# A change to a kernel

A Trainium2 kernel in raw Bass. Each change is traced through the code before it is run; then its result is given, and at the end why.

## The inputs

From the reference program:

~~~python
D_MODEL = 1024
BATCH = 1
SEQ = 512
DEPTH = 2
HG_HEADS = 4
HG_DK = 128
HG_DV = 128
HG_WIDTH = HG_HEADS * HG_DK
HG_CHUNK = 64
AT_HEADS = 8
AT_KV_HEADS = 2
AT_HEAD_DIM = 64
AT_WIDTH = AT_HEADS * AT_HEAD_DIM
AT_KV_WIDTH = AT_KV_HEADS * AT_HEAD_DIM
WINDOW = 128
ATT_BLOCK = 128
N_BRANCH = 2
D_FF = 2816
N_NORMS = 6
EPS = 1e-6
IN_SIZES = (HG_WIDTH, HG_WIDTH, HG_WIDTH, HG_WIDTH,
            AT_WIDTH, AT_KV_WIDTH, AT_KV_WIDTH, D_MODEL, D_MODEL)
D_IN = sum(IN_SIZES)
IN_SPLITS = tuple(int(v) for v in np.cumsum(IN_SIZES)[:-1])
D_BRANCH = 512
D_MIX = 3 * D_BRANCH
A_HEADS = 4
A_QK_DIM = 64
A_V_DIM = 2 * A_QK_DIM
A_QK_COLS = A_HEADS * 2 * A_QK_DIM
A_V_COLS = A_HEADS * A_V_DIM
B_HEADS = 4
B_QK_DIM = 64
B_V_DIM = 128
B_QK_COLS = B_HEADS * B_QK_DIM
B_V_COLS = B_HEADS * B_V_DIM
RET_CHUNK = 128
ROPE_BASE = 10000.0
C_GROUPS = 4
C_GROUP_DIM = D_BRANCH // C_GROUPS
POOL_WINDOWS = (2, 4, 8, 16)
NUM_BUCKETS = 32
MAX_DISTANCE = 128
Q_BLOCK = 128
def setup_inputs(seed=0):
    out = dict(first_inputs(seed))
    for name, value in second_inputs(seed + 1).items():
        if name != "x":
            out[name + "_2"] = value
    return out
def setup_inputs(seed=0):
    import zlib
    import numpy as np
    out = dict(_drawn_inputs(seed))
    spreads = {}
    factors = {'attn_sinks': 2.673, 'diff_subln_w_2': 5.914, 'pool_scale_2': 2.741, 'rel_bias_2': 5.241}
    for name, (base, spread) in spreads.items():
        noise = np.random.default_rng([zlib.crc32(name.encode()), seed]).standard_normal(out[name].shape)
        drawn = base * np.exp(spread * noise) if base else spread * noise
        out[name] = __import__('jax').numpy.asarray(drawn.astype(out[name].dtype))
    for name, factor in factors.items():
        out[name] = (out[name] * factor).astype(out[name].dtype)
    return out
~~~

## The kernel

This version passes the check below. Parts that the changes do not touch are left out, as marked.

~~~python
from contextlib import ExitStack, contextmanager
import numpy as np
import concourse.bass as bass
from concourse import mybir
F32 = mybir.dt.float32
F16 = mybir.dt.float16
I8 = mybir.dt.int8
ALU = mybir.AluOpType
ACT = mybir.ActivationFunctionType
AX = mybir.AxisListType
P = 128
T = 512
D = 1024
KD = D // P
DEPTH = 2
FF = 2816
KF = FF // P
EPS = 1e-6
NB = T // P
HG_HEADS = 4
LEVELS = (64, 32, 16, 8, 4, 2, 1)
AT_HEADS = 8
WSCALE = 1024.0
ASCALE = 64.0
DS = 1.0 / (WSCALE * ASCALE)
N_CONST = 16 * 2
SLOT = 2048
C_GN2, C_GN4, C_GNEXT, C_HG, C_SINK, C_LB, C_OMLB, NP1 = 0, 8, 16, 24, 25, 33, 37, 41
K_DIST, K_COS, K_SIN, K_REL, K_EDGE, NK = 0, 256, 768, 1280, 2176, 2240
C_NEXT2, C_SUBLN, C_PSCALE, C_LAMI, C_OMLAMI, C_DECAY, C_DL, NP2 = 0, 8, 9, 13, 14, 15, 23, 279
A_HEADS = B_HEADS = 4
# ... lines 32 to 38 stand in the diff
HT = T // 2
# ... lines 40 to 48 stand in the diff
MIX2_COL = dict(aq=0, ak=512, av=1024, ag=1536, bq=2048, bk=2304, bv=2560, bg=3072, cu=3584, cg=4096)
MIX2_UNITS = len(MIX2_ORDER)
MIX2_SLOTS = consecutive((0, 0, 0, 1) + (2,) * 14)
RET_SLOT, POOL_SLOT = 19, 28
POOL_ORDER = (0, 2, 3, 1)
RET_ORDER = ((0, 1, 2, 3), (0, 2, 3, 1))
DOWN = (3, 3, 4, 4, 4, 4)
DOWN_FIRST = (0, 3, 6, 10, 14, 18)
# ... lines 57 to 70 stand in the diff
            lev_pre=32, lev_exp=32, lev_done=32, off_done=4, o_done=4, o_ss=4, o_rt=4, o_rc=4, o_rb=4, sc_done=8, mx_ready=8, ex_done=8, pt_done=8,
            at_done=8, at_hi=8, s_clear=1, g_ready=2, lev_ready=32, lev_taken=32, off_taken=4, o_sq=4, o_ready=4, at_ready=8, p_ready=8, pt_ready=8, m_ready=8)
PER2 = dict(split=24, land0=32 * 12, land1=32 * 12, hi_split=24, unit_done=23, evac=MIX2_DVE, evac_a=MIX2_ACT, pre_act=2, act_done=2, y_park=4, y_done=4,
            dec_pre=4, dec_done=4, sc_done=16, mx_ready=16, ex_done=16, p_ready=16, pt_done=16,
            pt_ready=16, o_rc=8, o_done=8, o_sq=8, o_ss=8, o_rt=8, o_rb=8, o_cp=8, m_ready=12, rot_ready=2, rot_land=64, dup_land=32, ret_done=16, ret_ready=16, pw_land=16,
            pool_sum=1, pool_in=4, pool_done=4, pool_free=1, x_ready=4, rx=4, xn_ready=4, tp_done=8, hh_ready=8, h_ready=8)
SET_UP = dict(pre_act=PER1["pre_act"] + 1, act_done=PER1["act_done"] + 1)
LAST2 = dict(hi_split=21, land0=32 * 10, land1=32 * 11, gp_land=16)
class Tally:
    def __init__(self, **start):
        self.base, self.n, self.l, self.per, self.j, self.jper = dict(start), {}, 0, {}, 0, {}
    def next(self, name, by=1):
        self.n[name] = self.n.get(name, 0) + by
        return self.now(name)
    def now(self, name):
        v = self.base.get(name, 0) + self.n.get(name, 0)
        if self.per.get(name):
            v = self.l * self.per[name] + v
        if self.jper.get(name):
            v = self.j * self.jper[name] + v
        return v
    def at(self, name, count):
        return self.now(name) - self.n.get(name, 0) + count
# ... lines 94 to 105 left out
    def steps(self, reg, count, per):
        start = dict(self.n)
# ... lines 108 to 113 left out
def attn_steps(quarter):
    return [(step, at.index(quarter)) for step, at in sorted(enumerate(ATTN_STEPS), reverse=True) if quarter in at]
def build_program(nc, a, out):
    with ExitStack() as ctx:
# ... lines 118 to 144 left out
        arena = sb("arena", [P, 26048])
# ... lines 146 to 164 left out
        hq, hk, hG, hV, hgs = f32(0, 4, T), f32(8, 4, T), f32(16, 4, T), f32(24, NB, T), f32(32, 4, T)
        aq, ak, av = f32(40, 4, T), f32(48, T), f32(50.5, NB, P)
# ... lines 167 to 199 left out
        land = [sem("land0"), sem("land1")]
        hi_split = sem("hi_split")
        split = sem("split")
        unit_done = sem("unit_done")
        evac = sem("evac")
        evac_a = sem("evac_a")
        pre_act = sem("pre_act")
        act_done = sem("act_done")
        a_ready = sem("a_ready")
# ... lines 209 to 281 left out
        def _(sp):
# ... lines 283 to 294 left out
            def slot_free():
                sp.wait_ge(split, t.next("split"))
            def post_gain(src):
                sp.dma_start(gp[:], src).then_inc(gp_land, 16)
            def down_slot(s, src, first, n, cols):
                slot_free()
                half(s, 0, src[:, first:first + 2, cols], 2, HD)
                half(s, 2 * HD, src[:, first + 2:first + n, cols], n - 2, HD)
            def ffn(l, which):
                with sp.Fori(0, KF // 2) as j, t.steps(j, KF // 2, dict(split=2)):
                    for s in range(2):
                        col = bass.ds(j * 256 + s * P, P)
                        slot_free()
                        half(s, 1024, wg[which][l, :, :, col], KD, P)
                        half(s, 0, wu[which][l, :, :, col], KD, P)
                for i in range(12):
                    cols = slice((i // 6) * HD, (i // 6 + 1) * HD)
                    down_slot(i % 2, wd[which][l], DOWN_FIRST[i % 6], DOWN[i % 6], cols)
                    if i == 1:
                        post_gain(a["post_gains"][l, 2 * which])
            for b in range(2):
                sp.dma_start(x[:, b], x_in[:, b]).then_inc(x_land[b], 16)
            for l in range(DEPTH):
                with t.layers(0, PER1, 1):
# ... lines 319 to 325 stand in the diff
                    for n in range(4):
                        slot_free()
                        for e, w in enumerate((w_bh, w_ba)):
                            half(n % 2, e * 1024, w[l, :, :, n * 256:(n + 1) * 256], 4, 256)
                    for n in range(4):
                        down_slot(n % 2, w_out[l], 4 * (n % 2), 4, slice((n // 2) * HD, (n // 2 + 1) * HD))
                        if n == 1:
                            post_gain(a["post_gains"][l, 1])
                    ffn(l, 1)
            for l in range(DEPTH):
                with t.layers(0, PER2, 1):
                    for n, (kind, part) in enumerate(MIX2_ORDER):
                        first = MIX2_COL[kind] + part * 256
                        slot_free()
                        for e in range(2):
                            half(n % 2, e * 1024, w_in2[l, :, 4 * e:4 * e + 4, first:first + 256], 4, 256)
                        if l == 0 and n == 3:
                            sp.wait_ge(spread, 16 * A_HEADS)
                            sp.wait_ge(tp_done, 8 + 24 * DEPTH)
                            for hd in range(A_HEADS):
                                sp.dma_start(toep[:, hd], bass.AP(rel_copies.tensor, hd * P * 2 * T + P - 1, [[2 * T - 1, P], [1, TW]])).then_inc(toep_land, 16)
# ... lines 347 to 357 left out
        def _(pe):
            t = Tally(split=2)
# ... lines 360 to 365 left out
            def unit_ready(banks=True):
                pe.wait_ge(split, t.next("split"))
                if banks:
                    pe.wait_ge(evac, t.next("evac"))
# ... lines 370 to 381 left out
            def turned(banks, src, hf, g):
                if g >= 2:
                    pe.wait_ge(h_ready, t.now("h_ready") + 4 * hf + g - 1)
                for c in (2 * g, 2 * g + 1):
                    for i in range(2):
                        at = (c % 2) * HT + i * P
                        last = nc.tensor.transpose(banks[2 * hf + g % 2][:, at:at + P], src[:, 2 * hf + i, c * P:(c + 1) * P], ident[:])
                last.then_inc(tp_done, 1)
            def first_units(banks, at, old, src, by_unit=False):
                def part(i, g, hf):
                    hcol = slice(hf * HT, (hf + 1) * HT)
# ... lines 393 to 399 left out
                t.next("evac", 2)
                pe.wait_ge(split, t.next("split"))
                if by_unit:
                    for g in range(4):
                        pe.wait_ge(h_ready, base + g + 1)
                        part(0, g, 0)
                for g in range(4):
                    if not by_unit:
                        pe.wait_ge(h_ready, base + g + 1)
                        part(0, g, 0)
                    if g == 0:
                        pe.wait_ge(split, t.next("split"))
                    part(1, g, 0)
# ... lines 413 to 417 left out
                for g in range(4):
                    pe.wait_ge(h_ready, base + 5 + g)
                    last = part(0, g, 1)
                    if g == 0:
                        turned(old, src, 1, 3)
                last.then_inc(unit_done, 1)
                for g in range(4):
                    last = part(1, g, 1)
                last.then_inc(unit_done, 1)
# ... lines 427 to 439 left out
            def tail(banks, src, ks, acc, first, last_layer=False):
# ... lines 441 to 448 left out
                token_part(banks[3], 3, 0, ks[0], acc, first, False).then_inc(unit_done, 1)
# ... lines 450 to 457 left out
            def fast_unit(s, banks):
# ... lines 459 to 461 left out
                def part(ps, weight, moving, first):
# ... lines 463 to 478 left out
                pe.wait_ge(split, t.next("split"))
                pe.wait_ge(evac, t.next("evac"))
                part(alpha, gate_low, low(tok0), True).then_inc(prod, 1)
                part(beta, gate_high, high(tok0), True)
                pe.wait_ge(split_s, t.next("split_s"))
                pe.wait_ge(copied, t.next("copied"))
                part(alpha, s2, mixed(1), False).then_inc(prod, 1)
                part(gamma, s1, mixed(0), True).then_inc(prod, 1)
                pe.wait_ge(copied, t.next("copied"))
                part(alpha, s3, mixed(2), False).then_inc(prod, 1)
                pe.wait_ge(copied, t.next("copied"))
                part(gamma, s4, high(tok1), False)
                pe.wait_ge(copied, t.next("copied"))
                part(alpha, up_high, mixed(3), False).then_inc(unit_done, 1)
            def ffn(banks, old, by_unit=False):
                first_units(banks, up_at, old, xn, by_unit)
                for s in range(2):
                    pe.wait_ge(split, t.next("split"))
                    t.next("evac")
# ... lines 498 to 501 left out
                    last.then_inc(unit_done, 1)
                with pe.Fori(0, FAST // 2) as j, t.steps(j, FAST // 2, dict(split=2, evac=2, split_s=2, copied=8)):
# ... lines 504 to 509 left out
                for i in range(10):
                    unit_ready(banks=False)
                    if i < 6:
                        pe.wait_ge(a_ready, t.now("a_ready") + DOWN_FIRST[i] + DOWN[i])
                    if i in (0, 6):
                        pe.wait_ge(evac, t.now("evac") + (2 if i else 1))
# ... lines 516 to 518 left out
                    last.then_inc(unit_done, 1)
                tail(old, xn, (slot_ks(4), slot_ks(5)), acc, False)
                t.next("a_ready", KF)
# ... lines 522 to 531 left out
            def diag_scores(hd):
                pe.wait_ge(lev_taken, t.next("lev_taken"))
                for b in range(NB):
                    c = slice(b * P, (b + 1) * P)
                    last = nc.tensor.matmul(pm[1][:, c], hk[:, hd, c], hq[:, hd, c], start=True, stop=True)
# ... lines 537 to 561 left out
            def attn_scores(h):
# ... lines 563 to 566 left out
                elif h == 1:
# ... lines 568 to 571 left out
                for c in range(4):
                    r = slice(64 * (c % 2), 64 * (c % 2) + 64)
                    keys = ak if c % 2 == kv else ak_other
                    last = nc.tensor.matmul(pm[2 * kv + c % 2][:, (c // 2) * 256:(c // 2) * 256 + w],
                                            aq[r, 2 * kv + c // 2, n * P:(n + 1) * P], keys[r, (n + 1) * P - w:(n + 1) * P], start=True, stop=True)
# ... lines 577 to 585 left out
            def attn_out(h):
# ... lines 587 to 589 left out
                for c in range(4):
                    r = slice((c % 2) * 64, (c % 2) * 64 + 64)
                    for kb in range(nk):
                        last = nc.tensor.matmul(pm[2 * kv][r, (c // 2) * P:(c // 2 + 1) * P],
                                                av[:, n + 1 - nk + kb, kv * 64:kv * 64 + 64], PT[:, 4 * kv + c, kb * P:(kb + 1) * P],
                                                start=kb == 0, stop=kb == nk - 1)
                last.then_inc(at_done, 1)
            def mixer_slot(q):
                hd, step = divmod(q, 5)
                if step == 0 and 1 <= hd <= HG_HEADS:
                    head_out(hd - 1)
                if step == 1 and 1 <= hd <= HG_HEADS:
                    head_norm()
                if step == 2 and 1 <= hd <= HG_HEADS:
                    head_scale(pm[3])
                if hd < HG_HEADS:
                    if step < 4:
                        level_scores(2 * step)
                    if step < 3:
                        level_scores(2 * step + 1)
                    if step == 3:
                        diag_scores(hd)
                    if step == 4:
                        off_scores(hd)
# ... lines 614 to 624 left out
            def token_unit(s, width, blocks=range(NB)):
                for b in blocks:
                    c = slice(b * P, (b + 1) * P)
                    ps = pu[2 * s + b // 2][:, (b % 2) * 256:(b % 2) * 256 + width]
                    for k in range(KD):
                        at = (k // 4) * 4 * width + (k % 4) * width
                        w1, w2 = w_hi[:, s, at:at + width], w_lo[:, s, at:at + width]
                        last = product(ps, h_hi[:, k, c], h_lo[:, k, c], w1, w2, k == 0, k == KD - 1)
                return last
            def mixer():
                first_v, first_a = t.now("evac") + 2, t.now("evac_a")
                def mix_banks_free(n):
                    by_act, by_dve = evacuated(n - 1, True), evacuated(n - 1, False)
                    if by_act:
                        pe.wait_ge(evac_a, first_a + by_act)
                    if by_dve:
                        pe.wait_ge(evac, first_v + by_dve)
                t.next("evac", MIX_DVE - 2)
                t.next("evac_a", MIX_ACT)
                first_units(set_a, in_at, set_b, xn)
                for n, (kind, _) in list(enumerate(MIX_ORDER))[2:]:
                    s = n % 2
# ... lines 647 to 655 stand in the diff
                            last = col_half(s, i // 2, 256, range(4 * (i % 2), 4 * (i % 2) + 4))
                            if i == 3:
                                last.then_inc(unit_done, 1)
                            if i % 2 and slots:
                                mixer_slot(slots.pop(0))
                            attn(4 * (n - ATTN_UNIT) + i - 1)
                    else:
                        col_half(s, 0, 256)
                        if len(slots) > 1:
                            mixer_slot(slots.pop(0))
                        col_half(s, 1, 256).then_inc(unit_done, 1)
                    for q in slots:
                        mixer_slot(q)
                t.next("o_ready", HG_HEADS)
                branch = (([v[:] for v in ohg_hi], [v[:] for v in ohg_lo], pu),
                          ([oat_hi[:, c] for c in range(4)], [oat_lo[:, c] for c in range(4)], pm))
                def branch_part(n, br, e):
                    s = n % 2
                    r_hi, r_lo, banks = branch[br]
                    for k in range(4):
                        at = br * 1024 + k * 256 + e * P
                        last = product(banks[2 * s + e][:], *weights(s, at), r_hi[k], r_lo[k], k == 0, k == 3)
                    return last
                for quarter, (n, e) in enumerate(((0, 0), (0, 1), (1, 0), (1, 1)), 4 * (MIX_UNITS - ATTN_UNIT) - 1):
                    if e == 0:
                        unit_ready()
                        pe.wait_ge(evac_a, first_a + MIX_ACT - 1 + n)
# ... lines 683 to 686 left out
                for n in range(4):
# ... lines 688 to 692 left out
                    branch_part(n, 1, 1).then_inc(unit_done, 1)
# ... lines 694 to 696 left out
                for i in range(2):
                    unit_ready(banks=False)
                    if i == 0:
                        pe.wait_ge(evac, t.now("evac") + 1)
# ... lines 701 to 704 left out
                    last.then_inc(unit_done, 1)
                pe.wait_ge(evac, t.now("evac") + 2)
# ... lines 707 to 750 left out
            def mixer2_slot(q):
# ... lines 752 to 778 left out
                if 0 <= hd < B_HEADS and step == 1:
                    pe.wait_ge(ret_ready, t.next("ret_ready", NB))
                    if hd % 2 == 0:
                        pe.wait_ge(evac, t.at("evac", 2 + evacuated(MIX2_ORDER.index(("bv", hd // 2)) + 1, False, MIX2_ORDER)))
# ... lines 783 to 794 left out
            def unit_part(kind, s, i):
                if kind in ("av", "bv"):
                    return token_unit(s, 256, (i,))
                return col_half(s, i // 2, 256, range(4 * (i % 2), 4 * (i % 2) + 4))
            def mixer2(l):
                t.next("evac", MIX2_DVE - 2)
                t.next("evac_a", MIX2_ACT)
                first_units((set_a, pu)[l], in_at, (set_b, pm)[l], (xn, xn2)[l])
                begun = []
                for n, (kind, _) in list(enumerate(MIX2_ORDER))[2:]:
                    s = n % 2
                    slots = list(MIX2_SLOTS[n])
                    unit_ready(banks=False)
                    by_act = evacuated(n - 1, True, MIX2_ORDER)
                    if by_act:
                        pe.wait_ge(evac_a, t.at("evac_a", by_act))
                    pe.wait_ge(evac, t.at("evac", 2 + evacuated(n - 1, False, MIX2_ORDER)))
                    starts = slots[0:1] if len(slots) > 1 else [], slots[-1:]
                    for e in range(2):
# ... lines 814 to 818 left out
                        if e:
                            last.then_inc(unit_done, 1)
# ... lines 821 to 828 left out
                for i in range(4):
                    unit_ready(banks=False)
                    if i == 0:
                        pe.wait_ge(evac, t.now("evac") + 2)
                        for unit in range(2):
                            pe.wait_ge(evac_a, t.now("evac_a") - 1 + unit)
# ... lines 835 to 844 left out
                    last.then_inc(unit_done, 1)
# ... lines 846 to 864 left out
            for l in range(DEPTH):
                with t.layers(0, PER1, 1):
# ... lines 867 to 873 left out
        def _(v):
            t = Tally()
            V = nc.vector
            v.sem_inc(split, 2)
            v.sem_inc(evac, 2)
# ... lines 879 to 886 left out
            def set_up():
# ... lines 888 to 894 left out
                V.tensor_tensor(small[:, 8:12], b1, small[:, 0:4], ALU.subtract).then_inc(pre_act, 1)
                v.wait_ge(act_done, t.next("act_done"))
# ... lines 897 to 905 left out
            def lo(s, n=SLOT):
                t.next(f"land{s}", 32)
                v.wait_ge(hi_split, t.next("hi_split"))
                V.scalar_tensor_tensor(out=w_lo[:, s, 0:n], in0=stage[:, s, 0:n], scalar=WSCALE, in1=w_hi[:, s, 0:n],
                                       op0=ALU.mult, op1=ALU.subtract).then_inc(split, 1)
            def lo_first(i):
                t.next(f"land{i}", 32)
                v.wait_ge(hi_split, t.next("hi_split"))
                V.scalar_tensor_tensor(out=first_w[i][1], in0=stage[:, i], scalar=WSCALE, in1=first_w[i][0],
                                       op0=ALU.mult, op1=ALU.subtract).then_inc(split, 1)
# ... lines 916 to 941 left out
            def split_h(banks, hf, g, gain):
                v.wait_ge(hh_ready, t.next("hh_ready"))
                for c in (2 * g, 2 * g + 1):
                    last = V.scalar_tensor_tensor(out=h_lo[:, c, hf * HT:(hf + 1) * HT], in0=banks[2 * hf + g % 2][:, (c % 2) * HT:(c % 2 + 1) * HT],
                                                  scalar=gain[:, c:c + 1], in1=h_hi[:, c, hf * HT:(hf + 1) * HT], op0=ALU.mult, op1=ALU.subtract)
# ... lines 947 to 965 left out
            def normed(dst, bank, scale=1.0):
                return V.tensor_scalar(dst, bank, DS * scale, None, ALU.mult)
            def plain_evac(banks, f, s):
                t.next("unit_done")
                v.wait_ge(act_done, t.next("act_done"))
                V.scalar_tensor_tensor(out=tb[:, s], in0=banks[2 * s + 1][:], scalar=DS * ASCALE, in1=tc[:, s], op0=ALU.mult, op1=ALU.mult).then_inc(evac, 1)
# ... lines 972 to 974 left out
                V.tensor_tensor(a_lo[:, f], tb[:, s].unsqueeze(1), a_hi[:, f], ALU.subtract).then_inc(a_ready, 1)
# ... lines 976 to 1011 left out
            def low_direct(s):
                v.wait_ge(hi_split, t.next("hi_split"))
                V.scalar_tensor_tensor(out=w_lo[:, s, 512:], in0=stage[:, s, 512:], scalar=WSCALE, in1=w_hi[:, s, 512:],
                                       op0=ALU.mult, op1=ALU.subtract).then_inc(split, 1)
# ... lines 1016 to 1022 left out
            def gate_second(s, banks):
                v.wait_ge(unit_done, t.next("unit_done"))
                V.tensor_tensor(ta[:, s, HT:], sc[:, 4 * s + 1], banks[2][:, 0:HT], ALU.add).then_inc(pre_act, 1)
# ... lines 1026 to 1031 left out
            def gated(s, banks):
                v.wait_ge(act_done, t.next("act_done"))
                V.scalar_tensor_tensor(out=tb[:, s, 0:HT], in0=banks[0][:, 0:HT], scalar=DS * ASCALE, in1=tc[:, s, 0:HT], op0=ALU.mult, op1=ALU.mult)
                V.scalar_tensor_tensor(out=tb[:, s, HT:], in0=sc[:, 4 * s + 2], scalar=DS * ASCALE, in1=tc[:, s, HT:],
                                       op0=ALU.mult, op1=ALU.mult).then_inc(evac, 1)
            def gated_low(s, f):
                v.wait_ge(ah_ready, t.next("ah_ready"))
                V.tensor_tensor(a_lo[:, f], tb[:, s].unsqueeze(1), a_hi[:, f], ALU.subtract).then_inc(a_ready, 1)
# ... lines 1040 to 1044 left out
            def ffn(banks, old, gain, layer=None):
# ... lines 1046 to 1069 left out
                with v.Fori(0, FAST // 2 - 1) as j, t.steps(j, FAST // 2 - 1, dict(unit_done=2, land0=32, land1=32, act_done=2, hi_split=2, copied=8,
# ... lines 1071 to 1084 left out
                for i in range(10):
                    t.next("unit_done")
# ... lines 1087 to 1089 left out
                t.next("unit_done")
# ... lines 1091 to 1096 left out
            def decayed(p):
# ... lines 1098 to 1100 left out
                q, k = hq[:, hd], hk[:, hd]
# ... lines 1102 to 1117 left out
                        return w.rearrange("p (n u l) -> p n u l", u=2, l=LEVELS[i])[:, :, 1]
                    n = P // (2 * LEVELS[i])
                    V.copy_predicated(S[:, :, 0:P].rearrange("p b (n u l) -> p b n u l", u=2, l=LEVELS[i])[:, :, :, 1],
                                      late(mask[:, i]).unsqueeze(1).to_broadcast([P, NB, n, LEVELS[i]]),
                                      pm[i % 2][:, 0:T // 2].rearrange("p (b n l) -> p b n l", b=NB, l=LEVELS[i])).then_inc(lev_taken, 1)
                else:
                    V.copy_predicated(S[:, :, 0:P], mask[:, i].unsqueeze(1).to_broadcast([P, NB, P]),
                                      pm[i % 2][:].rearrange("p (b c) -> p b c", b=NB)).then_inc(lev_taken, 1)
            def levels(*ps):
                for p in ps:
                    if p + 2 < 8 * HG_HEADS:
                        decayed(p + 2)
                v.drain()
                for p in ps:
                    hd, i = divmod(p, 8)
                    if i == 0 and hd:
                        v.wait_ge(o_done, t.next("o_done"))
                    if i < len(LEVELS):
                        merge(i)
            def invert_head():
# ... lines 1138 to 1143 stand in the diff
                V.tensor_tensor(tc[:, 0], tc[:, 0], hgs[:, hd], ALU.mult)
                v.drain()
                V.tensor_copy(ohg_hi[hd], tc[:, 0])
                v.drain()
                V.tensor_tensor(ohg_lo[hd], tc[:, 0], ohg_hi[hd], ALU.subtract).then_inc(o_ready, 1)
            def attn_softmax(h):
                n, kv = divmod(h, 2)
                w = P if n == 0 else 2 * P
                mine, mx, neg, sink = (slice(at + 4 * kv, at + 4 * kv + 4) for at in (0, 0, 8, 16))
                v.wait_ge(sc_done, t.next("sc_done"))
                for c in range(4):
                    ps = pm[2 * kv + c % 2][:, (c // 2) * 256:(c // 2) * 256 + w]
                    V.scalar_tensor_tensor(out=L[:, 4 * kv + c, 0:w], in0=cst[:, K_DIST + 2 * P - w:K_DIST + 2 * P],
                                           scalar=-2.0 ** -(4 * kv + c + 1.0), in1=ps, op0=ALU.mult, op1=ALU.add)
                v.drain()
                V.reduce_max(small[:, mx], L[:, mine, 0:w], AX.X)
                v.drain()
                sinks = lp[:, C_SINK + 4 * kv:C_SINK + 4 * kv + 4]
                V.tensor_tensor(small[:, mx], small[:, mx], sinks, ALU.max)
                v.drain()
# ... lines 1164 to 1184 left out
            def mixer_slot(q, unit_work=None):
                hd, step = divmod(q, 5)
                if hd < HG_HEADS:
                    if step < 3:
                        levels(hd * 8 + 2 * step, hd * 8 + 2 * step + 1)
                    elif step == 3:
                        levels(hd * 8 + 6)
                        merge(7)
                    else:
                        levels(hd * 8 + 7)
                    if unit_work:
                        unit_work()
                if step == 1 and 1 <= hd <= HG_HEADS:
                    invert_head()
                if step == 2 and 1 <= hd <= HG_HEADS:
                    head_post(hd - 1)
                if unit_work and hd >= HG_HEADS:
                    unit_work()
# ... lines 1203 to 1208 left out
            def mixer():
                first_a = t.now("evac_a")
                lo(1)
                def unit_work(n):
                    kind, part = MIX_ORDER[n]
                    s = n % 2
                    banks = set_a[2 * s:2 * s + 2] if n < 2 else pu[2 * s:2 * s + 2]
                    if n == 2:
                        v.drain()
                    if n and evacuated(n, True) > evacuated(n - 1, True):
                        v.wait_ge(evac_a, first_a + evacuated(n, True))
                    if n == 2:
                        first_levels()
                    if kind in ACT_KINDS:
                        t.next("unit_done")
                    else:
                        v.wait_ge(unit_done, t.next("unit_done"))
                    if kind in ("hi", "av"):
                        w = P if kind == "av" else 256
                        for b in range(NB):
                            dst = av[:, b] if kind == "av" else hV[:, b, part * 256:(part + 1) * 256]
                            last = normed(dst, banks[b // 2][:, (b % 2) * 256:(b % 2) * 256 + w])
                        last.then_inc(evac, 1)
# ... lines 1232 to 1238 stand in the diff
                        v.wait_ge(evac_a, first_a + evacuated(n + 1, True))
                        for e in range(2):
                            c = 2 * part + e
                            V.tensor_scalar(ta[:, e], tb[:, e], lp[:, C_OMLB + c:C_OMLB + c + 1], lp[:, C_LB + c:C_LB + c + 1], ALU.mult, ALU.add)
                            V.tensor_scalar(hk[:, c], tc[:, e], lp[:, C_OMLB + c:C_OMLB + c + 1], None, ALU.mult)
                        v.drain()
                        V.tensor_scalar(ta[:], ta[:], 2.0 ** -64, None, ALU.max).then_inc(pre_act, 1)
                        v.wait_ge(act_done, t.next("act_done"))
                        for e in range(2):
                            for b in range(NB):
                                last = V.tensor_tensor_scan(hG[:, 2 * part + e, b * P:(b + 1) * P], ones[:], tb[:, e, b * P:(b + 1) * P], 0.0, ALU.mult, ALU.add)
                        last.then_inc(g_ready, 1)
                for n in range(ATTN_UNIT):
                    slots = list(MIX_SLOTS[n])
                    for q in slots[:-1]:
                        mixer_slot(q)
                    if slots:
                        mixer_slot(slots[-1], lambda: unit_work(n))
                    else:
                        unit_work(n)
                first_slot, second_slot = MIX_SLOTS[ATTN_UNIT]
                mixer_slot(first_slot)
                attn_softmax(0)
                attn_probs(0)
                mixer_slot(second_slot)
                attn_softmax(1)
                attn_low(0)
                unit_work(ATTN_UNIT)
# ... lines 1267 to 1269 left out
                unit_work(ATTN_UNIT + 1)
# ... lines 1271 to 1274 left out
                unit_work(ATTN_UNIT + 2)
# ... lines 1276 to 1280 left out
                unit_work(ATTN_UNIT + 3)
# ... lines 1282 to 1284 left out
                unit_work(ATTN_UNIT + 4)
# ... lines 1286 to 1288 left out
                unit_work(ATTN_UNIT + 5)
# ... lines 1290 to 1292 left out
                t.next("evac_a", MIX_ACT)
                v.wait_ge(evac_a, first_a + MIX_ACT)
                for n in range(4):
                    s = n % 2
                    v.wait_ge(unit_done, t.next("unit_done"))
# ... lines 1298 to 1301 left out
                    last.then_inc(evac, 1)
# ... lines 1303 to 1315 left out
                for n in range(2):
                    t.next("unit_done")
                    lo(n)
                park(set_a, 1.0)
                t.next("unit_done")
                turn(set_b, xn, post, lp[:, C_GN4:C_GN4 + KD])
            pending = []
            def settle():
                if pending:
                    v.wait_ge(evac_a, t.at("evac_a", pending.pop()))
            def layer_scalars():
# ... lines 1327 to 1332 left out
                V.reduce_sum(small[:, 8:10], prod, AX.X).then_inc(pre_act, 1)
                v.wait_ge(act_done, t.next("act_done"))
# ... lines 1335 to 1337 left out
                V.tensor_scalar(small[:, 24:32], small[:, 16:24], 1.0, None, ALU.subtract).then_inc(pre_act, 1)
# ... lines 1339 to 1346 left out
                v.wait_ge(act_done, t.next("act_done"))
# ... lines 1348 to 1402 left out
            def mixer2_slot(q, between):
# ... lines 1404 to 1433 left out
                if 0 < hd <= B_HEADS and step == 1:
                    v.wait_ge(evac_a, t.at("evac_a", evacuated(MIX2_ORDER.index(("bg", (hd - 1) // 2)) + 1, True, MIX2_ORDER)))
# ... lines 1436 to 1443 left out
            def pool_post():
                for gr in POOL_ORDER:
                    v.drain()
                    v.wait_ge(evac_a, t.at("evac_a", evacuated(MIX2_ORDER.index(("cg", gr // 2)) + 1, True, MIX2_ORDER)))
# ... lines 1448 to 1451 left out
            def evacuate2(l, n):
                kind, part = MIX2_ORDER[n]
# ... lines 1454 to 1456 left out
                if kind in ACT_KINDS:
                    t.next("unit_done")
                    pending.append(evacuated(n + 1, True, MIX2_ORDER))
                else:
                    v.wait_ge(unit_done, t.next("unit_done"))
                if kind in ("av", "bv"):
                    dst, first = dV if kind == "av" else bV, part * 256
                    for b in range(NB):
                        last = normed(dst[:, b, first:first + 256], banks[b // 2][:, (b % 2) * 256:(b % 2) * 256 + 256])
                    last.then_inc(evac, 1)
                elif kind in ("aq", "bk"):
                    for e in range(2):
                        dst = bk[:, e] if kind == "bk" else daq[:, 2 * part + e]
                        last = normed(dst, banks[e][:], 0.125)
                    last.then_inc(evac, 1)
                    if kind == "bk":
                        v.drain().then_inc(rot_ready, 1)
                elif kind not in ACT_KINDS:
                    for e in range(2):
                        if kind == "ak":
                            dst = dak[:, 2 * part + e]
                        elif kind == "bq":
                            dst = bq[:, e]
                        else:
                            dst = cu[:, 2 * part + e, PAD:PAD + T]
                        last = normed(dst, banks[e][:])
                    last.then_inc(evac, 1)
            def mixer2(l):
# ... lines 1485 to 1488 left out
                for n in range(2, MIX2_UNITS):
                    slots = list(MIX2_SLOTS[n])
# ... lines 1491 to 1495 left out
                    if len(slots) > 1:
                        mixer2_slot(slots.pop(0), low)
                    else:
                        low()
                    if slots:
                        mixer2_slot(slots[0], evacuate)
# ... lines 1502 to 1506 left out
                t.next("evac_a", MIX2_ACT)
                for i in range(4):
                    v.wait_ge(unit_done, t.next("unit_done"))
# ... lines 1510 to 1513 left out
                t.next("unit_done")
# ... lines 1515 to 1546 left out
            for l in range(DEPTH):
                with t.layers(0, dict(PER1, **({} if l else SET_UP)), 1):
# ... lines 1549 to 1552 left out
            for l in range(DEPTH):
                with t.layers(0, dict(PER2, **LAST2) if l else PER2, 1):
# ... lines 1555 to 1559 left out
        def _(s_):
            t = Tally(evac=2)
            A = nc.scalar
            def hi(s, n=SLOT):
                s_.wait_ge(land[s], t.next(f"land{s}", 32))
                s_.wait_ge(unit_done, t.next("unit_done"))
                A.activation(w_hi[:, s, 0:n], stage[:, s, 0:n], ACT.Copy, scale=WSCALE).then_inc(hi_split, 1)
            def hi_after_tail():
                s_.wait_ge(land[1], t.next("land1", 32))
                A.activation(w_hi[:, 1], stage[:, 1], ACT.Copy, scale=WSCALE).then_inc(hi_split, 1)
            def hi_first(i):
                s_.wait_ge(land[i], t.next(f"land{i}", 32))
                A.activation(first_w[i][0], stage[:, i], ACT.Copy, scale=WSCALE).then_inc(hi_split, 1)
            def act(out_, in_, func, scale=1.0):
                s_.wait_ge(pre_act, t.next("pre_act"))
                A.activation(out_, in_, func, scale=scale).then_inc(act_done, 1)
# ... lines 1576 to 1596 left out
            def split_h(banks, hf, g, gain):
                s_.wait_ge(tp_done, t.next("tp_done"))
                for c in (2 * g, 2 * g + 1):
                    last = A.activation(h_hi[:, c, hf * HT:(hf + 1) * HT], banks[2 * hf + g % 2][:, (c % 2) * HT:(c % 2 + 1) * HT],
                                        ACT.Copy, scale=gain[:, c:c + 1])
                last.then_inc(hh_ready, 1)
            def turn(banks, gain, q=None):
# ... lines 1604 to 1620 left out
                hi(0)
                for g in range(4):
                    split_h(banks, 1, g, gain)
            def ffn(banks, old, gain, set_up=False):
                def gate_act(of, s):
                    s_.wait_ge(unit_done, t.next("unit_done"))
                    A.activation(tc[:, s], of[2 * s][:], ACT.Silu, scale=DS).then_inc(act_done, 1)
# ... lines 1628 to 1640 left out
                def silu(s):
                    s_.wait_ge(pre_act, t.next("pre_act"))
                    A.activation(tc[:, s], ta[:, s], ACT.Silu, scale=DS).then_inc(act_done, 1)
                def gated_high(s, f):
                    s_.wait_ge(evac, t.next("evac"))
                    A.activation(a_hi[:, f], tb[:, s].unsqueeze(1), ACT.Copy).then_inc(ah_ready, 1)
                def step(s, f, plain=False):
                    alpha, beta, gamma = sets[s]
                    s_.wait_ge(land[1 - s], t.next(f"land{1 - s}", 32))
                    if plain:
                        s_.wait_ge(evac, t.next("evac"))
                        gate_act(old, 1 - s)
                        direct(1 - s, 512, 1280)
                    else:
                        s_.wait_ge(unit_done, t.next("unit_done"))
# ... lines 1656 to 1658 left out
                    direct(1 - s, 1280, 2048).then_inc(hi_split, 1)
# ... lines 1660 to 1672 left out
                s_.wait_ge(evac, t.next("evac"))
                gate_act(old, 0)
                s_.wait_ge(land[0], t.next("land0", 32))
                direct(0, 512, 2048).then_inc(hi_split, 1)
                high_sums(0, 0, 4)
                step(0, None, plain=True)
                t.next("evac", PLAIN - 2)
                with s_.Fori(0, FAST // 2 - 1) as j, t.steps(j, FAST // 2 - 1, dict(unit_done=2, land0=32, land1=32, pre_act=2, prod=8, s_ready=2, evac=2)):
                    step(1, bass.ds(j * 2 + PLAIN, 1))
                    step(0, bass.ds(j * 2 + PLAIN + 1, 1))
                for s in range(2):
                    hi(s, DOWN[s] * HD)
# ... lines 1685 to 1694 left out
                for i in range(10):
                    hi(i % 2, DOWN[(i + 2) % 6] * HD)
# ... lines 1697 to 1715 left out
            def mixer_slot(q):
                hd, step = divmod(q, 5)
                if step == 0 and 1 <= hd <= HG_HEADS:
                    s_.wait_ge(o_done, t.next("o_done"))
                    A.activation(sq[:, 0], pm[2][:], ACT.Square)
                    A.activation(sq[:, 1], pm[2][:], ACT.Copy).then_inc(o_sq, 1)
                if hd < HG_HEADS:
                    for p in ((hd * 8 + 2 * step, hd * 8 + 2 * step + 1) if step < 3 else (hd * 8 + step + 3,)):
                        if step == 4:
                            s_.wait_ge(off_done, t.next("off_done"))
                            A.activation(S[:, 0, P:], pm[2][:, 0:3 * P], ACT.Copy)
                            A.activation(S[:, 1, P:3 * P], pm[3][:, 0:2 * P], ACT.Copy)
                            A.activation(S[:, 2, P:2 * P], pm[3][:, 2 * P:3 * P], ACT.Copy).then_inc(off_taken, 1)
                        if p + AHEAD < 8 * HG_HEADS:
                            decays(p + AHEAD)
                if step == 1 and 1 <= hd <= HG_HEADS:
                    s_.wait_ge(o_ss, t.next("o_ss"))
                    root(r_col[:, NB:], pm[3][:, 0:NB], 1.0 / P).then_inc(o_rt, 1)
# ... lines 1734 to 1753 left out
            def gate(n):
                part = MIX_ORDER[n][1]
                for e in range(2):
                    last = A.activation(gates[:, 2 * part + e], pu[2 * (n % 2) + e][:], ACT.Tanh, scale=0.5 * DS)
                last.then_inc(evac_a, 1)
            def mixer():
                first_v = t.now("evac")
                t.next("evac", MIX_DVE + 4)
                hi_after_tail()
                for n, (kind, part) in enumerate(MIX_ORDER[:ATTN_UNIT]):
# ... lines 1764 to 1767 left out
                    for q in MIX_SLOTS[n][:-1]:
                        mixer_slot(q)
                    if n < 2:
                        s_.wait_ge(unit_done, t.next("unit_done"))
                    else:
                        hi(n % 2)
                    for q in MIX_SLOTS[n][-1:]:
                        mixer_slot(q)
                    if kind == "ak":
                        s_.wait_ge(evac, first_v + evacuated(n + 1, False))
                        for g in range(2):
                            A.dma_start(ak_other[64 * g:64 * g + 64], ak[64 * (g ^ 1):64 * (g ^ 1) + 64]).then_inc(ak_land, 16)
                    if kind == "hf":
# ... lines 1781 to 1783 left out
                        last.then_inc(evac_a, 1)
                        act(tb[:], ta[:], ACT.Ln)
                    elif kind in ("hq", "hg"):
                        for e in range(2):
                            last = A.activation(dict(hq=hq, hg=hgs)[kind][:, 2 * part + e], banks[e][:], ACT.Silu, scale=DS)
                        last.then_inc(evac_a, 1)
                    elif kind == "gate":
                        gate(n)
                for q in MIX_SLOTS[ATTN_UNIT]:
                    mixer_slot(q)
                attn_exp(0)
                hi(0)
                gate(ATTN_UNIT)
# ... lines 1797 to 1800 left out
                hi(1)
                attn_high(1)
                attn_exp(2)
                gate(ATTN_UNIT + 1)
# ... lines 1805 to 1807 left out
                hi(0)
                gate(ATTN_UNIT + 2)
# ... lines 1810 to 1812 left out
                hi(1)
                gate(ATTN_UNIT + 3)
# ... lines 1815 to 1818 left out
                hi(0)
                attn_high(5)
                attn_exp(6)
                gate(ATTN_UNIT + 4)
                attn_taken(6)
                attn_exp(7)
                hi(1)
                attn_high(6)
                gate(ATTN_UNIT + 5)
                attn_taken(7)
                attn_high(7)
                for n in range(4):
                    hi(n % 2)
                root(zero[:, 1:2], ones[:, 0:1], 1.0)
                for n in range(2):
                    hi(n)
# ... lines 1835 to 1876 left out
            def mixer2(l):
                hi_after_tail()
                for n, (kind, part) in enumerate(MIX2_ORDER):
                    if n < 2:
                        t.next("unit_done")
                    else:
                        hi(n % 2)
                    if kind in ACT_KINDS:
                        for e in range(2):
                            last = A.activation(dict(ag=dgs, bg=bgs, cg=cgs)[kind][:, 2 * part + e], pu[2 * (n % 2) + e][:], ACT.Silu, scale=DS)
                        last.then_inc(evac_a, 1)
# ... lines 1888 to 1896 left out
                for i in range(4):
                    hi(i % 2)
                if l < DEPTH - 1:
                    turn(pm, lp2[:, C_NEXT2:C_NEXT2 + KD])
                else:
                    t.next("unit_done")
# ... lines 1903 to 1925 left out
            s_.wait_ge(land[0], t.next("land0", 32))
            A.activation(w_hi[:, 0], stage[:, 0], ACT.Copy, scale=WSCALE).then_inc(hi_split, 1)
            for sem_, dst, src in ((consts, pk1[:], "pk1"), (consts, pk2[:], "pk2"), (cst_land, mask[:], "mask"), (cst_land, cst[:], "cst")):
                A.dma_start(dst, a[src]).then_inc(sem_, 16)
            for l in range(DEPTH):
                with t.layers(0, dict(PER1, **({} if l else SET_UP)), 1):
# ... lines 1932 to 1934 left out
            for l in range(DEPTH):
                with t.layers(0, dict(PER2, **LAST2) if l else PER2, 1):
                    mixer2(l)
        @block.gpsimd
        def _(g):
# ... lines 1940 to 1999 left out
            for l in range(DEPTH):
                with t.layers(0, PER1, 1):
                    h_forms(NB, l == 0)
                    g.wait_ge(unit_done, t.at("unit_done", U_FFN + 1))
                    clear_mixer()
                    recurrence()
                    t.next("unit_done", 2 * U_FFN + U_MIX)
# ... lines 2007 to 2015 left out
            for l in range(DEPTH):
                with t.layers(0, dict(pool_free=1), 1):
# ... lines 2018 to 2084 left out
~~~

## The check

Each version is built for the chip and then run in the instruction-level simulator with its race detector on. The run must end, and the outputs must be finite and agree with the reference within bounds. A version can fail by a data race, a semaphore race, a deadlock, NaN or inf, wrong values, a read of memory that it has not written, or a refusal by the build. The simulator fills memory that was never written with NaN and refuses most reads of bytes that still belong to an earlier tile.

## Change 1, to the kernel above

~~~diff
--- before.py
+++ after.py
@@ -32,7 +32,7 @@
 POOL_WINDOWS = (2, 4, 8, 16)
 PAD = 8
 TW = T + 3 * P
-MIX_ORDER = [("hf", 0), ("hq", 0), ("hf", 1), ("hi", 0), ("hq", 1), ("aq", 0), ("hg", 0), ("aq", 1), ("hi", 1), ("aq", 2), ("hg", 1), ("aq", 3),
+MIX_ORDER = [("hf", 0), ("hq", 0), ("hf", 1), ("hi", 0), ("hq", 1), ("aq", 0), ("hg", 0), ("hi", 1), ("aq", 1), ("hg", 1),
              ("gate", 0), ("ak", 0), ("gate", 1), ("av", 0)] + [("gate", n) for n in range(2, 8)]
 MIX_COL = dict(hq=0, hf=512, hi=1024, hg=1536, aq=2048, ak=2560, av=2688, gate=2816)
 MIX_UNITS = len(MIX_ORDER)
@@ -40,9 +40,9 @@
 HD = D // 2
 def consecutive(counts):
     return [tuple(range(sum(counts[:i]), sum(counts[:i + 1]))) for i in range(len(counts))]
-MIX_SLOTS = consecutive((0, 0, 0, 1, 2, 1, 2, 1, 2, 1, 2, 1, 2, 2, 2, 2, 2, 0, 0, 0, 0, 0))
+MIX_SLOTS = consecutive((0, 0, 0, 1) + (2,) * 11 + (0,) * 5)
 AHEAD = 4
-ATTN_UNIT = 16
+ATTN_UNIT = 14
 ATTN_STEPS = ((0, 3, 5, 8, 11, 14, 17, 20), (3, 6, 9, 12, 15, 18, 21, 24), (4, 7, 10, 13, 16, 19, 22, 25))
 MIX2_ORDER = [("aq", 0), ("ak", 0), ("av", 0), ("aq", 1), ("ak", 1), ("ag", 0), ("av", 1), ("ag", 1), ("cu", 0), ("cu", 1),
               ("bq", 0), ("bk", 0), ("bv", 0), ("bg", 0), ("bv", 1), ("bg", 1), ("cg", 0), ("cg", 1)]
@@ -57,14 +57,14 @@
 OUT2_LATE = (8, 10, 11, 9)
 PLAIN = 4
 FAST = KF - PLAIN
-FFN_SLOTS, MIX_ALL = 22 + 12, 22 + 4 + 4
+FFN_SLOTS, MIX_ALL = 22 + 12, MIX_UNITS + 4 + 4
 U_FFN, U_MIX = FFN_SLOTS - 1, MIX_ALL - 1
 ACT_KINDS = ("hf", "hq", "hg", "gate", "ag", "bg", "cg")
 def evacuated(n, by_act, order=MIX_ORDER):
     return sum((kind in ACT_KINDS) == by_act for kind, _ in order[:n])
 MIX_ACT, MIX_DVE = evacuated(MIX_UNITS, True), evacuated(MIX_UNITS, False)
 MIX2_ACT, MIX2_DVE = evacuated(MIX2_UNITS, True, MIX2_ORDER), evacuated(MIX2_UNITS, False, MIX2_ORDER)
-PER1 = dict(split=98, land0=32 * 49, land1=32 * 49, hi_split=98, unit_done=95, evac=44 + MIX_DVE + 4, evac_a=MIX_ACT, a_ready=44, pre_act=2 + 2 * FAST, act_done=46,
+PER1 = dict(split=96, land0=32 * 48, land1=32 * 48, hi_split=96, unit_done=93, evac=44 + MIX_DVE + 4, evac_a=MIX_ACT, a_ready=44, pre_act=2 + 2 * FAST, act_done=46,
             prod=8 * FAST, copied=8 * FAST, s_ready=2 * FAST, s_split=2 * FAST, split_s=2 * FAST, ah_ready=2 * FAST, tf_ready=8, tf_hi=8, forms_ready=2, wh_ready=6,
             y0_sq=12, y_park=12, y_done=12, y_sq=12, rt=12, ak_land=32, x_ready=12, rx=12, xn_ready=12, tp_done=24, hh_ready=24, h_ready=24,
             bias_ready=3, gp_land=48,
@@ -319,7 +319,7 @@
                     ffn(l, 0)
                     for i, (kind, part) in enumerate(MIX_ORDER):
                         slot_free()
-                        n = P if kind in ("aq", "ak", "av") else 256
+                        n = P if kind in ("ak", "av") else 256
                         first = MIX_COL[kind] + part * n
                         for e in (1, 0):
                             half(i % 2, e * 4 * n, w_in[l, :, 4 * e:4 * e + 4, first:first + n], 4, n)
@@ -647,9 +647,14 @@
                     slots = list(MIX_SLOTS[n])
                     unit_ready(banks=False)
                     mix_banks_free(n)
-                    if kind in ("hi", "av"):
-                        token_unit(s, 256 if kind == "hi" else P).then_inc(unit_done, 1)
-                    elif kind in ("ak", "aq"):
+                    if kind == "hi":
+                        token_unit(s, 256, range(2))
+                        if len(slots) > 1:
+                            mixer_slot(slots.pop(0))
+                        token_unit(s, 256, range(2, NB)).then_inc(unit_done, 1)
+                    elif kind == "av":
+                        token_unit(s, P).then_inc(unit_done, 1)
+                    elif kind == "ak":
                         col_half(s, 0, P).then_inc(unit_done, 1)
                     elif n >= ATTN_UNIT:
                         for i in range(4):
@@ -1138,6 +1143,7 @@
                 v.wait_ge(o_rt, t.next("o_rt"))
                 V.reciprocal(r_col[:, NB:], r_col[:, NB:]).then_inc(o_rc, 1)
             def head_post(hd):
+                v.wait_ge(evac_a, t.at("evac_a", evacuated(MIX_ORDER.index(("hg", hd // 2)) + 1, True)))
                 v.wait_ge(o_rb, t.next("o_rb"))
                 V.scalar_tensor_tensor(out=tc[:, 0], in0=sq[:, 1], scalar=lp[:, C_HG:C_HG + 1], in1=pm[3][:], op0=ALU.mult, op1=ALU.mult)
                 v.drain()
@@ -1232,7 +1238,9 @@
                     elif kind == "ak":
                         normed(ak, banks[0][:]).then_inc(evac, 1)
                     elif kind == "aq":
-                        normed(aq[:, part], banks[0][:], 0.125).then_inc(evac, 1)
+                        for e in range(2):
+                            last = normed(aq[:, 2 * part + e], banks[e][:], 0.125)
+                        last.then_inc(evac, 1)
                     if n >= 2:
                         lo(s)
                     if kind == "hf":
~~~

### Trace

1. Hunks in order.
 - `MIX_ORDER`: four 128-wide `aq` units become two; 22 units become 20; `hi` 1 moves to index 7, `hg` 1 to 9.
 - `MIX_SLOTS`, `ATTN_UNIT`: slots per unit are respread; attention starts at unit 14.
 - `MIX_ALL`, `PER1`: `split` and `hi_split` 96, `land` 32*48, `unit_done` 93; `evac` and `evac_a` follow `MIX_DVE` and `MIX_ACT`.
 - Loader: `aq` loads 256 columns.
 - TensorE: `hi` is cut around a slot; `aq` falls to the generic branch with `pu[2s]`, `pu[2s+1]`.
 - `head_post`: new wait on `evac_a`.
 - VectorE: `aq` evacuates two banks into `aq[:, 2*part+e]`.

2. Order and slot counts. The new list is 0 hf0, 1 hq0, 2 hf1, 3 hi0, 4 hq1, 5 aq0, 6 hg0, 7 hi1, 8 aq1, 9 hg1, 10 gate0, 11 ak, 12 gate1, 13 av, 14 to 19 gates 2 to 7. `(0,0,0,1)+(2,)*11+(0,)*5` has 20 entries and sums to 23. The slots needed are 4 heads × 5 plus three of `hd` = 4, which is 23. Unit 14 is the last two-slot entry, so `first_slot, second_slot = MIX_SLOTS[ATTN_UNIT]` unpacks 21 and 22. Six units remain from `ATTN_UNIT`, matching the six `unit_work(ATTN_UNIT + k)` calls and the six late `gate` calls. The quarter start `4 * (MIX_UNITS - ATTN_UNIT) - 1` is 23, as with 22 and 16.

3. Per-layer totals. `FFN_SLOTS` is 34 and `MIX_ALL` is 28. Splits: 34·2 + 28 = 96. Each parity takes half, 48 loads of 32. Units: 33·2 + 27 = 93. `MIX_DVE` is hi 2, aq 2, ak, av = 6; `MIX_ACT` is hf 2, hq 2, hg 2, gate 8 = 14. VectorE raises `evac` once per `aq` unit, on the second `normed`, so six increments occur. All constants agree, and 20 is even, so the stage parity entering the branch units is kept.

4. Does the wider `aq` load fit and hit the right columns? `first = 2048 + part*256`, and the halves go to offsets 0 and 1024 of a 2048-element slot: full, not over. Parts 0 and 1 cover columns 2048 to 2559, ending where `ak=2560` begins. `hi` and `lo` convert the whole slot by default. The generic branch runs `col_half(s, 0, 256)` and `col_half(s, 1, 256)`, the form used for `hq` and `hg`, whose consumers read `pu[2s+e]`. `aq` was built as `f32(40, 4, T)`, so indices 0..3 are in range, and head pairs keep their order. `normed` reads one PSUM tensor and writes SBUF, legal for VectorE.

5. Are the banks freed before reuse? Unit 7 (hi1) uses s=1, last held by unit 5 (aq0). `mix_banks_free(7)` asks for `evacuated(6, False)` = hi0, aq0 = 2, and the `aq` increment sits after both banks are read. Unit 8 needs unit 6 (hg0): `evacuated(7, True)` = hf, hq, hf, hq, hg = 5. Unit 10 needs unit 8: `evacuated(9, False)` = 4, with aq1 the fourth. Each wait names the right predecessor. VectorE evacuates in program order and increments on the last instruction of a unit, behind the earlier one in its strict FIFO.

6. Are operands ready at the moved slots? Slots: unit 3 takes 0; 4: 1, 2; 5: 3, 4; 6: 5, 6; 7: 7, 8; 8: 9, 10; 9: 11, 12; 10: 13, 14; 11: 15, 16. From unit 10 on, the pairs are those old unit 12 onward had.
 - `hV`: head 0 output is at slot 5 in unit 6, after `mix_banks_free(5)` required hi0. Head 1 is at slot 10. Head 2 is at slot 15 in unit 11, where `evacuated(10, False)` = 4 includes hi1.
 - `hq` 1: VectorE's first need for head 2 is `decayed(16)`, from p=14 in slot 8. `unit_work(5)` has by then waited for `evacuated(5, True)` = 4, which covers hq1. TensorE's diagonal product for head 2 is slot 13, later.
 - `aq`, `ak`: attention scores begin in unit 14, whose `mix_banks_free(14)` requires `evacuated(13, False)` = 5, up to ak. av is sixth, required at unit 15 before quarter step 4.

7. `hgs` in `head_post`. Head 0 is finished at slot 7, the first slot of unit 7, before `unit_work(7)`, which used to supply the wait for hg0. Is the read now unordered? The new line waits `t.at("evac_a", evacuated(7, True))` = layer base + 5, the hg0 increment. Head 2 (slot 17) waits for `evacuated(10, True)` = 6, hg1. `t.at` subtracts the running count, and VectorE's `t.next("evac_a", MIX_ACT)` comes only after the last head, so the layer base is right provided nothing advances it in the unprinted FFN lines; `evac_a=MIX_ACT` per layer leaves no room for that. Closed by the added line.

8. Can that wait deadlock? ScalarE in unit 6 runs slot 5, `hi(0)`, slot 6, then the hg0 activations. Slot 6's `root` needs `o_ss` from TensorE's slot 6, which follows ScalarE's `o_sq` in slot 5. VectorE's slot 6 runs `levels`, `unit_work(6)` needing `hi_split` from ScalarE's `hi(0)`, then `invert_head`. None needs VectorE's slot 7. For slot 12, `head_post(1)` needs hg0, long done. For slot 17, hg1 is issued in unit 9. No cycle.

9. The cut `hi` unit. In unit 7 TensorE computes blocks 0 and 1 into `pu[2]`, runs slot 7, then blocks 2 and 3 into `pu[3]` with the `unit_done`. Slot 7 on TensorE scales head 0, needing VectorE's `o_rc` from slot 6, already ahead of VectorE's unit 7 work. ScalarE runs slot 7 before `hi(1)` waits on unit 7, and VectorE runs slot 7 before its unit work, so all three engines take slot 7 before that unit's completion. Slot banks are `pm`, unit banks `pu`, so the accumulation group of a unit is not touched. In unit 3 only one slot exists, so the pop is skipped and slot 0 follows the unit.

10. The two-slot `aq` units (5: steps 3, 4; 8: steps 4, 0). TensorE runs half, first slot, half with increment, last slot. ScalarE's slot 4 waits for `off_done`, produced after unit 5's increment that `hi(1)` needed. In unit 8 slot 9 comes first on all three engines, and slot 10's output waits on nothing from unit 8's evacuation. No inversion.

11. Lines that stay unseen: the arena aliases and the GpSimd recurrence. `aq[:, 1]` is now written in unit 5 rather than 7, at offsets 40 to 48, beside `aq[:, 0]`, which was already written in unit 5; hi1 is written one unit earlier, and its half 0 is written in unit 3. Nothing printed shows another live use there.

12. Weighing: no count, bank or operand order fails. The riskiest new access is the `hgs` read at slot 7, and the `evac_a` wait in `head_post` closes it. The forecast is a pass, with residual doubt on unprinted lines.

Verdict before the run: it passes the check (chance of passing: 86 in 100).

### Result

The version passed the check. It also gave the right result on a Trainium2 chip.

## Why change 1 passed

A near version failed with a data race:

~~~text
RaceCondition: Single-core race (core 0)
READ(arena) without proper synchronization with prior op WRITE(arena) which is Activation instruction #346, but this READ is only synchronized with Activation instructions through #345.
Prior Instruction I-17594 : ACT Activation out=[dt.float32@arena_set+8192:[[26048, 128], [1, 512]]] in=[dt.float32@pu0_set:[[512, 128], [1, 512]], 0, 0.0000152587890625, 0] func=ActivationFunctionType.Silu 
Current Instruction I-13684 : DVE TensorTensor out=[dt.float32@tc_set:[[1024, 128], [1, 512]]] in=[dt.float32@tc_set:[[1024, 128], [1, 512]], dt.float32@arena_set+8192:[[26048, 128], [1, 512]]] op=AluOpType.mult 
~~~

From that version to this one:

~~~diff
--- before.py
+++ after.py
@@ -1144,4 +1144,5 @@
                 V.reciprocal(r_col[:, NB:], r_col[:, NB:]).then_inc(o_rc, 1)
             def head_post(hd):
+                v.wait_ge(evac_a, t.at("evac_a", evacuated(MIX_ORDER.index(("hg", hd // 2)) + 1, True)))
                 v.wait_ge(o_rb, t.next("o_rb"))
                 V.scalar_tensor_tensor(out=tc[:, 0], in0=sq[:, 1], scalar=lp[:, C_HG:C_HG + 1], in1=pm[3][:], op0=ALU.mult, op1=ALU.mult)
~~~

The easiest break is the `hgs` read in `head_post`. The message's Silu reads `pu0` and writes `arena_set+8192`; `f32(32, 4, T)` starts at 32 KiB, which is 8192 floats, so the bytes are `hgs[:, 0]`, written by unit 6 (`hg` 0). The reader is `V.tensor_tensor(tc[:, 0], tc[:, 0], hgs[:, hd], ALU.mult)` for head 0, in slot 7.

In the passing kernel before the change, slot 7 was the first slot of unit 8. `unit_work(7)` had already executed `v.wait_ge(evac_a, first_a + evacuated(n, True))`, which is 5 and covers `hg` 0. The respread slots put slot 7 first in unit 7, ahead of that wait. `o_rb` does not replace it: ScalarE's `root` in slot 6 precedes the Silu of the same unit, so that chain can finish with the Silu outstanding.

The added `v.wait_ge(evac_a, t.at("evac_a", ...))` waits for layer base + 5, raised by the second Silu of the unit. For heads 2 and 3 it waits for base + 6. The rule, from the code and the message, is that a cross-engine read needs a wait from which the producer's completion follows, here the wait on the unit's `evac_a` increment. The Trainium skill's overview likewise says engines synchronise only through semaphores.

The trace in hindsight. The forecast was right. Step 7 decided it: it named the lost `unit_work(7)` wait and the added line, and its 5 and 6 recount correctly. The recounts agree: 23 slots, 96 splits, 93 units, six `evac` and 14 `evac_a` increments over the units of `MIX_ORDER`, and the bank waits 2, 5 and 4.

Step 10's "waits on nothing from unit 8's evacuation" and step 9's "Slot banks are `pm`" rest partly on left-out lines such as `head_out`. Step 11 admits unseen aliases; it also omits that `aq[:, 2]` and `aq[:, 3]` move from units 9 and 11 to unit 8. The passing run, on simulator and chip, settles these doubts for this version.

To carry over. When slots are moved relative to the units that feed them, check each cross-engine read in a slot for a wait that used to come from an earlier unit's work, and confirm that a wait from which the producer's completion follows still precedes the read.
